# A change to a kernel

A Trainium2 kernel in raw Bass. Each change is traced through the code before it is run; then its result is given, and at the end why.

## The inputs

From the reference program:

~~~python
D_MODEL = 1024
BATCH = 1
SEQ = 512
DEPTH = 1
GRID_W = 64
CTX_LEN = 256
MLA_HEADS = 8
QK_NOPE = 64
QK_ROPE = 32
QK_DIM = QK_NOPE + QK_ROPE
V_DIM = 64
Q_LORA = 384
KV_LORA = 256
ROPE_THETA = 10000.0
Q_BLOCK = 128
F_GROUPS = 4
F_GROUP_DIM = 128
D_F = F_GROUPS * F_GROUP_DIM
OFF_Q = 0
OFF_KV = OFF_Q + Q_LORA
OFF_KPE = OFF_KV + KV_LORA
OFF_F = OFF_KPE + QK_ROPE
OFF_GA = OFF_F + D_F
OFF_GB = OFF_GA + D_MODEL
N_IN = OFF_GB + D_MODEL
N_EXPERTS = 16
D_EXPERT = 512
CAPACITY_FACTOR = 2
EPS = 1e-6
LRU_HEADS = 16
LRU_HEAD_DIM = 64
D_LRU = LRU_HEADS * LRU_HEAD_DIM
SC_GROUPS = 8
SC_GROUP_DIM = 64
D_SC = SC_GROUPS * SC_GROUP_DIM
D_MIX = D_LRU + D_SC
D_IN = 2 * D_LRU + 3 * D_SC
LRU_CONV_WIDTH = 4
SC_CONV_WIDTH = 3
RG_C = 8.0
D_FF = 3 * D_MODEL
FFN_CONV_WIDTH = 3
_drawn_inputs = setup_inputs
def setup_inputs(seed=0):
    out = dict(first_inputs(seed))
    for name, value in second_inputs(seed + 1).items():
        if name != "x":
            out[name + "_2"] = value
    return out
def setup_inputs(seed=0):
    import zlib
    import numpy as np
    out = dict(_drawn_inputs(seed))
    spreads = {}
    factors = {'ctx': 5.746,
     'c_ctx': 4.001,
     'b_mod': 3.425,
     'norm1_g': 8.0,
     'q_a_norm_g': 8.0,
     'kv_a_norm_g': 8.0,
     'w_q_up': 3.367,
     'q_norm_g': 8.0,
     'k_norm_g': 8.0,
     'norm2_g': 7.982,
     'norm1_g_2': 3.651,
     'lru_ba_2': 64.0,
     'lru_bx_2': 64.0,
     'norm2_g_2': 22.408,
     'final_g_2': 7.484,
     'lru_conv_b_2': 8.0}
    for name, (base, spread) in spreads.items():
        noise = np.random.default_rng([zlib.crc32(name.encode()), seed]).standard_normal(out[name].shape)
        drawn = base * np.exp(spread * noise) if base else spread * noise
        out[name] = __import__('jax').numpy.asarray(drawn.astype(out[name].dtype))
    for name, factor in factors.items():
        out[name] = (out[name] * factor).astype(out[name].dtype)
    return out
~~~

## The kernel

This version passes the check below. Parts that the changes do not touch are left out, as marked.

~~~python
import concourse.bass as bass
from concourse import mybir
from contextlib import ExitStack
F32 = mybir.dt.float32
F32R = mybir.dt.float32r
I32 = mybir.dt.int32
ALU = mybir.AluOpType
ACT = mybir.ActivationFunctionType
AX = mybir.AxisListType
P = 128
T = 512
TC = 256
TK = T + TC
D = 1024
KD = D // P
EPS = 1e-6
H = 8
# ... lines 18 to 24 left out
TT = T // P
# ... lines 26 to 29 left out
PAIRS = NE // 2
LRU = 8
SC = 4
FF = 3072 // P
QUARTERS = 4
FQ = FF // QUARTERS
# ... lines 36 to 42 left out
B = 128
# ... lines 44 to 58 left out
        self.at = {}
    def add(self, *name):
        assert name not in self.at, name
        self.at[name] = len(self.at)
# ... lines 63 to 68 left out
        self.tiles = Order()
        self.bank, self.freed, self.prev = [], [], []
# ... lines 71 to 75 left out
    def phase(self, nb):
        self.nb, self.start = nb, len(self.tiles)
# ... lines 78 to 92 left out
    def freed_count(self, t):
        return self.freed[t][1]
def section_start(name, split_only):
    n = 0
    for s, k, split in SECTIONS:
# ... lines 98 to 103 left out
    for _, k, split in SECTIONS:
# ... lines 105 to 110 left out
SPLIT0 = {s: section_start(s, True) for s, _, sp in SECTIONS if sp}
RAW_N = {s: sum(k for _, k, _ in SECTIONS[:i]) for i, (s, _, _) in enumerate(SECTIONS)}
RAW0 = {s: section_start(s, False) for s, _, sp in SECTIONS}
LAST_SPLIT = SPLIT0["w_in_2"]
# ... lines 115 to 119 left out
def blocks(base, first, count, width=B):
    return range(base + first // CH, base + (first + count * width - 1) // CH + 1)
# ... lines 122 to 163 left out
SPLITS = split_steps()
# ... lines 165 to 172 stand in the diff
    for g in range(4):
# ... lines 174 to 249 left out
    def combine(i, j):
# ... lines 251 to 257 left out
    for i in range(PAIRS):
# ... lines 259 to 269 left out
        p.add("act_t", i, by=("act_t_done", i + 1), bank=2)
# ... lines 271 to 295 stand in the diff
    p.phase(5)
    for q in range(QUARTERS):
# ... lines 298 to 303 left out
PLAN = make_plan()
TILE = PLAN.tiles
LAST = PLAN.last_user
NSPLIT = len(RAW_OF_SPLIT)
def split_due(c):
    n = RAW_OF_SPLIT[c] - NRAW
# ... lines 310 to 316 stand in the diff
SPLIT_DUE = [split_due(c) for c in range(NSPLIT)]
FFN0 = TILE["ff_g", 0, 0]
FFN_TILES = 2 * FQ + KD
FFN_CHUNKS = 9
def build(nc, stream, cols_d, x_d, ctx_d, router_d, wab_d, rope_d, rot_d, dftc_d, ident_d, iota_d, out):
    with ExitStack() as ctx:
        base = 16512
        def at(name, kb, shape, dt=F32):
            return nc.alloc_sbuf_tensor_at(name, shape, dt, offset=base + int(kb * 1024))
        def sem(name):
            return ctx.enter_context(nc.semaphore(name))
# ... lines 328 to 331 left out
        R = 80
        x1 = at("x1", R + 96, [P, KD, T])
        cols = at("cols", R + 122.75, [P, NCOLS])
        mod = at("mod", R + 124.25, [P, 48, 2])
# ... lines 336 to 349 left out
        h_hi = at("h_hi", R + 0, [P, KD, T], F32R)
        h_lo = at("h_lo", R + 16, [P, KD, T], F32R)
# ... lines 352 to 401 left out
        m_hi = at("m_hi", R + 0, [P, KD, T], F32R)
# ... lines 403 to 408 stand in the diff
        h2t = at("h2t", R + 56, [P, TT, D])
# ... lines 410 to 418 left out
        slots = at("slots", R + 118, [NE, T])
# ... lines 420 to 425 left out
        aff_m = at("aff_m", R + 122.5625, [P, TT])
# ... lines 427 to 439 stand in the diff
        sc_c = at("sc_c", R + 112, [P, T])
        sc_cx = at("sc_cx", R + 114, [P, T])
        sc_acc = at("sc_acc", R + 116, [P, T])
# ... lines 443 to 458 stand in the diff
        ex_used = sem("ex_used")
# ... lines 460 to 464 left out
        freed_act = sem("freed_act")
        freed_dve = sem("freed_dve")
        hi_done = sem("hi_done")
        lo_done = sem("lo_done")
# ... lines 469 to 473 left out
        modb_done = sem("modb_done")
# ... lines 475 to 480 left out
        sq_done = sem("sq_done")
        sq_summed = sem("sq_summed")
        pre_done = sem("pre_done")
# ... lines 484 to 490 left out
        resid_done = sem("resid_done")
# ... lines 492 to 494 left out
        bc_full = sem("bc_full")
# ... lines 496 to 504 left out
        silu_e = sem("silu_e")
        act_done = sem("act_done")
        act_t_done = sem("act_t_done")
        conv_done = sem("conv_done")
        a_sq_done = sem("a_sq_done")
# ... lines 510 to 517 left out
        sp_done = sem("sp_done")
# ... lines 519 to 528 stand in the diff
        def bank(*name):
            return psum[:, PLAN.bank[TILE[name]], :]
        def full(eng, *name):
            eng.wait_ge(tile_full, TILE[name] + 1)
        @block.sync
        def _(sp):
# ... lines 535 to 547 left out
            def refill(n):
                split, k = CHUNKS[n - NRAW]
# ... lines 550 to 562 left out
                    sp.wait_ge(tile_full, LAST["split", LAST_SPLIT - NHL + (m - NRAW) // 2] + 1)
# ... lines 564 to 573 left out
        def _(pool):
            nc.gpsimd.memset(ones[:], 1.0).then_inc(ones_done, 1)
            def lo(c, slot, raw_slot):
# ... lines 577 to 582 stand in the diff
                for t in range(TT):
# ... lines 584 to 610 left out
            def modulation_b():
# ... lines 612 to 614 left out
                def chunk(i, c):
                    slot = (n + c) % NRAW
                    pool.wait_ge(raw_full[slot], i * 16 + 16 * ((n + c) // NRAW + 1))
                    for m in range(2):
                        w = raw[:, slot, m * KD * B:(m + 1) * KD * B].rearrange("p (k c) -> p k c", k=KD)
                        ins = nc.gpsimd.tensor_tensor(w, w, x_cond, ALU.mult)
# ... lines 621 to 641 left out
        def _(pe):
            mm = nc.tensor.matmul
            seen = [0]
            def open_tile(*name):
                t = TILE[name]
                prev = PLAN.prev[t]
                if prev is not None:
                    pe.wait_ge(freeing[PLAN.freed[prev][0]], PLAN.freed_count(prev))
                return psum[:, PLAN.bank[t], :]
            def weights(base, off, width):
                c, o = base + off // CH, off % CH
                assert o + width <= CH
                if c + 1 > seen[0]:
                    pe.wait_ge(w_lo_done, c + 1)
                    seen[0] = c + 1
                return w_hi[:, c % NHL, o:o + width], w_lo[:, c % NHL, o:o + width]
            def mm3(o, w, x, start, stop):
                mm(o, w[0], x[0], start=start, stop=False)
                mm(o, w[0], x[1], start=False, stop=False)
                return mm(o, w[1], x[0], start=False, stop=stop)
            def done(ins):
                ins.then_inc(tile_full, 1)
            def project(o, base, off, width, ks, x_of):
                for i, k in enumerate(ks):
                    last = mm3(o, weights(base, off + i * width, width), x_of(k), i == 0, i == len(ks) - 1)
                return last
# ... lines 668 to 671 left out
                o = open_tile("mod", g)
# ... lines 673 to 691 left out
            def columns(o, at, src, tiles, rows=P, start=True, stop=True):
                for t in range(tiles):
                    last = mm(o[:, at + t:at + t + 1], src[:, t * P:(t + 1) * P], one[0:rows, :],
                              start=start and t == 0, stop=stop, skip_group_check=True)
                return last
            def broadcast(o, at, tiles, rows=P):
                for t in range(tiles):
                    last = mm(o[0:rows, t * P:(t + 1) * P], rcol[:, at + t:at + t + 1].to_broadcast([P, rows]), ident[:],
                              start=True, stop=True)
                return last
            rcols = [0]
            def wait_rcol():
                rcols[0] += 1
                pe.wait_ge(rcol_done, rcols[0])
# ... lines 706 to 715 left out
            o, o2 = open_tile("bc_x"), open_tile("bc_c")
            wait_rcol()
            done(broadcast(o, 0, TT))
            done(broadcast(o2, TT, 2))
# ... lines 720 to 732 stand in the diff
# ... lines 733 to 735 left out
            pe.wait_ge(lo_done, SPLITS["hc", KD - 1] + 1)
# ... lines 737 to 869 left out
            project_two((open_tile("attn_o", 0), open_tile("attn_o", 1)),
                        lambda i, k: weights(SPLIT0["wo"], (i * 4 + k) * B, B), att_x, SPLITS["attn", 0], 4)
# ... lines 872 to 884 stand in the diff
                        lambda i, k: weights(SPLIT0["w_out"], (i * 8 + k) * B, B), merged_x, SPLITS["m", 0])
# ... lines 886 to 893 stand in the diff
# ... lines 894 to 927 left out
                o = open_tile("gates", i)
# ... lines 929 to 938 left out
                o = open_tile("combine", i, j)
# ... lines 940 to 961 left out
            for i in range(PAIRS):
# ... lines 963 to 967 left out
                o = open_tile("gate_e", i)
# ... lines 969 to 993 left out
                for half in range(2):
                    o = open_tile("ye", i, half)
                    for c in range(2):
                        last = two_blocks(o, a_of, m0 + 8 + 2 * half + c, 2 * c, FE)
# ... lines 998 to 1006 stand in the diff
                    o = open_tile(name, j)
# ... lines 1008 to 1038 stand in the diff
                if t < 0:
                    pe.wait_ge(resid_done, q * KD + RES2 + t + KD + 1)
                elif t < 2 * FQ:
# ... lines 1042 to 1048 stand in the diff
                    if c + 1 > got[0]:
                        pe.wait_ge(w_lo_done, q * FFN_CHUNKS + ffc + c + 1)
                        got[0] = c + 1
# ... lines 1052 to 1058 stand in the diff
                        bank_free(q, t + 1)
                        for k in range(FQ):
                            pe.wait_ge(lo_done, q * FQ + SPLITS["ff", 0, k] + 1)
# ... lines 1062 to 1069 left out
                    bank_free(q, t)
# ... lines 1071 to 1088 stand in the diff
            nsplit = [0]
            def split_weights(t):
# ... lines 1091 to 1100 left out
            def take(*name):
                split_weights(TILE[name])
                full(act, *name)
                return bank(*name)
            def hi(dst, src, **kw):
                A(dst, src, ACT.Identity if "bias" in kw else ACT.Copy, **kw).then_inc(hi_done, 1)
            pres = [0]
            def hi_of_pre(dst, src, **kw):
                pres[0] += 1
                act.wait_ge(pre_done, pres[0])
                hi(dst, src, **kw)
# ... lines 1112 to 1210 left out
            for j in range(KD):
                split_weights(TILE["attn_o", j])
                if j >= 1:
# ... lines 1214 to 1228 stand in the diff
            for j in range(KD):
                act.wait_ge(h2_pre, j + 1)
                A(h2[:, j, :], h2[:, j, :], ACT.Identity, bias=mod[:, 3 * KD + j, 0:1]).then_inc(h2_done, 1)
# ... lines 1232 to 1248 left out
            for i in range(PAIRS):
# ... lines 1250 to 1252 left out
                A(gate_s[:], bank("gate_e", i), ACT.Silu).then_inc(silu_e, 1)
# ... lines 1254 to 1268 stand in the diff
                    act.wait_ge(lru_b_done, j)
                A(e_i[:], take("lru_i", j), ACT.Sigmoid, bias=col("lru_bx_2", j)).then_inc(freed_act, 1)
                act.wait_ge(freed_act, PLAN.freed_count(TILE["lru_r", j]))
                A(lru_v[:, j, :], lru_a[:, j, :], ACT.Tanh, scale=c8[:, j:j + 1]).then_inc(av_done, 1)
            def lru_decay():
                for j in range(LRU):
                    A(lru_a[:, j, :], lru_a[:, j, :], ACT.Exp, scale=nc8[:, j:j + 1]).then_inc(act_seq, 1)
# ... lines 1276 to 1282 stand in the diff
            act.wait_ge(sp_done, 1)
# ... lines 1284 to 1302 stand in the diff
                hi(ysc_hi[:, j, :], sc_y[:])
# ... lines 1304 to 1324 stand in the diff
            assert pres[0] == pf
            for q in range(QUARTERS):
# ... lines 1327 to 1333 stand in the diff
                        A(acc[:, g % 2, :], o, ACT.Copy, scale=wcol).then_inc(acc_done, 1)
                    act.wait_ge(accg_done, g + 1)
                    A(ff_gl[:, g % 2, :], acc_g[:, g % 2, :], ACT.Gelu_apprx_tanh).then_inc(glu_done, 1)
                    act.wait_ge(pre_done, pf + g + 1)
                    if i == 0 and q >= 1:
                        full(act, "ff_o", q - 1, KD - 1)
# ... lines 1340 to 1346 stand in the diff
        @block.vector
        def _(dve):
            V = nc.vector
            n = [0]
            def link(ins):
                n[0] += 1
                ins.then_inc(dve_seq, 1)
                dve.wait_ge(dve_seq, n[0])
            def pre_(ins):
                ins.then_inc(pre_done, 1)
            def lo(dst, src, hi_part, *name):
                dve.wait_ge(hi_done, SPLITS[name] + 1)
                return V.tensor_tensor(dst, src, hi_part.bitcast(F32), ALU.subtract)
            def take(*name):
                full(dve, *name)
                return bank(*name)
            def free(ins):
                ins.then_inc(freed_dve, 1)
# ... lines 1365 to 1367 left out
                free(V.tensor_tensor(mod[:, 4 * g:4 * g + 4, :], take("mod", g)[:, 0:8].rearrange("p (m c) -> p m c", c=2),
                                     b, ALU.add))
# ... lines 1370 to 1393 left out
            def modulation_x(c):
                dve.wait_ge(raw_full[c % NRAW], 16 * (c // NRAW + 1))
                for k in range(KD):
# ... lines 1397 to 1399 left out
                    else:
                        ins = V.scalar_tensor_tensor(out=macc_x[:, c, :], in0=w, scalar=s, in1=macc_x[:, c, :],
# ... lines 1402 to 1421 left out
            def norm(count, pre_of, mk_pre, mk_lo):
                for j in range(count + 1):
                    if j < count:
                        pre_(mk_pre(j))
                    if j >= 1:
                        mk_lo(j - 1).then_inc(lo_done, 1)
            def mk0(src, a, r, w):
                def f(j):
                    if j >= 2:
                        dve.wait_ge(lo_done, SPLITS[w, j - 2] + 1)
                    elif w == "hc":
                        dve.wait_ge(lo_done, SPLITS["h", KD - 2 + j] + 1)
                    return V.scalar_tensor_tensor(out=pre[:, j % 2, 0:src.shape[2]], in0=src[:, j, :], scalar=a[:, j:j + 1],
                                                  in1=r, op0=ALU.mult, op1=ALU.mult)
                return f
            def lo0(dst, hi_t, i, w, width):
                def f(j):
                    dve.wait_ge(hi_done, SPLITS[w, j] + 1)
                    return V.scalar_tensor_tensor(out=dst[:, j, :], in0=pre[:, j % 2, 0:width], scalar=mod[:, j, i:i + 1],
                                                  in1=hi_t[:, j, :].bitcast(F32), op0=ALU.add, op1=ALU.subtract)
# ... lines 1442 to 1555 left out
            def residual(j, name, base, scale=None):
                o = take(*name)
                if scale is None:
                    ins = V.tensor_tensor(x1[:, j, :], o, x1[:, j, :], ALU.add)
                else:
                    ins = V.scalar_tensor_tensor(out=x1[:, j, :], in0=o, scalar=scale, in1=x1[:, j, :],
                                                 op0=ALU.mult, op1=ALU.add)
                ins.then_inc(resid_done, 1)
            nrms = [0]
            def inverse():
# ... lines 1566 to 1577 stand in the diff
            lg = take("logits")[:, 0:TT * NE].rearrange("p (t e) -> p t e", t=TT)
            link(V.tensor_reduce(aff_m[:], lg, AX.X, ALU.max))
            V.tensor_tensor(aff[:], lg, aff_m[:].unsqueeze(2).to_broadcast([P, TT, NE]), ALU.subtract).then_inc(logit_max, 1)
# ... lines 1581 to 1604 left out
            def combined(i, j):
                residual(j, ("combine", i, j), 0, mod[:, 5 * KD + j, 0:1])
# ... lines 1607 to 1617 left out
            for i in range(PAIRS):
# ... lines 1619 to 1637 left out
                for half in range(2):
                    dve.wait_ge(hi_done, SPLITS["ye", i, half] + 1)
                    w = slice(half * T, half * T + T)
# ... lines 1641 to 1661 stand in the diff
# ... lines 1662 to 1669 left out
# ... lines 1670 to 1677 stand in the diff
                u = conv_u[:, j % 3, :]
                tap = lambda k: col("lru_conv_w_2", k * LRU + j)
# ... lines 1680 to 1684 left out
                V.scalar_tensor_tensor(out=u[:, 3:T], in0=o[:, 0:T - 3], scalar=tap(0), in1=u[:, 3:T],
                                       op0=ALU.mult, op1=ALU.add).then_inc(conv_done, 1)
            def lru_gates(j):
                dve.wait_ge(freed_act, PLAN.freed_count(TILE["lru_i", j]))
# ... lines 1689 to 1706 stand in the diff
                link(V.tensor_scalar(sc_acc[:], sc_cx[:], tap(2), None, ALU.mult))
                for k in (1, 0):
# ... lines 1709 to 1714 stand in the diff
                dve.wait_ge(lo_done, SPLITS["y_sc", j] + 1)
# ... lines 1716 to 1718 left out
            for j in range(LRU):
                dve.wait_ge(mult_done, j + 1)
                link(V.tensor_tensor(lru_b[:, j, :], lru_b[:, j, :], lru_v[:, j, :], ALU.mult))
# ... lines 1722 to 1739 stand in the diff
                    if i < FQ:
                        g = q * FQ + i
# ... lines 1742 to 1747 stand in the diff
# ... lines 1748 to 1757 left out
                    if i >= 1:
                        g = q * FQ + i - 1
# ... lines 1760 to 1766 stand in the diff
def kernel(**inputs):
# ... lines 1768 to 1772 left out
    def tiles(w, m=B):
# ... lines 1774 to 1784 left out
    norm = 1.0 / np.sqrt(T * P)
# ... lines 1786 to 1804 left out
    mod = tiles(w_mod)
# ... lines 1806 to 1828 left out
    w2 = a["w_in_2"][0]
# ... lines 1830 to 1879 left out
~~~

## The check

Each version is built for the chip and then run in the instruction-level simulator with its race detector on. The run must end, and the outputs must be finite and agree with the reference within bounds. A version can fail by a data race, a semaphore race, a deadlock, NaN or inf, wrong values, a read of memory that it has not written, or a refusal by the build. The simulator fills memory that was never written with NaN and refuses most reads of bytes that still belong to an earlier tile.

## Change 1, to the kernel above

~~~diff
--- before.py
+++ after.py
@@ -165,8 +165,10 @@
 GROUPS = PAIRS // 2
 RES2 = 2 * KD + PAIRS * KD
 PRE_Q = 2 * KD + QL + KL
-PRE_SC = PRE_Q + 2 * H + 2 * KD
-PRE_FF = PRE_SC + SC + LRU + KD
+PRE_SC = PRE_Q + 2 * H + KD
+PRE_FF = PRE_SC + SC + LRU
+GATES_AFTER = {3: (0,), 4: (1, 2), 5: (3,), 6: (4,), 7: (5,)}
+GATES_LAST = (6, 7)
 def make_plan():
     p = Plan()
     s1 = SPLIT0["s1"]
@@ -271,25 +273,27 @@
         xe(i, 1)
         for half in range(2):
             p.add("ye", i, half, by=("lo_done", SPLITS["ye", i, half] + 1), bank=3 + half)
-    p.phase(6)
     for j in range(KD):
-        p.add("combine", PAIRS - 1, j, by=("resid_done", RES2 - KD + j + 1))
+        p.add("combine", PAIRS - 1, j, by=("resid_done", RES2 - KD + j + 1), bank=(0, 1, 2, 5)[j % 4])
     w = SPLIT0["w_in_2"]
+    def lru_gates(i):
+        p.add("lru_r", i, by="act")
+        p.add("lru_i", i, by="act")
     for j in range(LRU):
-        p.add("lru_x", j, by=("conv_done", j + 1), split=blocks(w, j * 8 * B, 8))
-        if j >= 2:
-            p.add("lru_r", j - 2, by="act")
-            p.add("lru_i", j - 2, by="act")
+        if j == 2:
+            p.phase(6)
+        p.add("lru_x", j, by=("conv_done", j + 1), split=blocks(w, j * 8 * B, 8), bank=3 + j if j < 2 else None)
+        for i in GATES_AFTER.get(j, ()):
+            lru_gates(i)
     for j in range(SC):
-        p.add("sc_c", j, by="act", split=blocks(w, (LRU + 3 * j) * 8 * B, 8))
+        p.add("sc_c", j, split=blocks(w, (LRU + 3 * j) * 8 * B, 8))
         if j == 0:
-            for i in (LRU - 2, LRU - 1):
-                p.add("lru_r", i, by="act")
-                p.add("lru_i", i, by="act")
+            for i in GATES_LAST:
+                lru_gates(i)
         p.add("sc_x", j, split=blocks(w, (LRU + 3 * j + 1) * 8 * B, 8))
         p.add("sc_b", j, by=("pre_done", PRE_SC + j + 1), split=blocks(w, (LRU + 3 * j + 2) * 8 * B, 8))
     for j in range(LRU):
-        p.add("lru_gate", j, by="act", split=blocks(w, (LRU + 3 * SC + j) * 8 * B, 8))
+        p.add("lru_gate", j, by=("gl_in", j + 1), split=blocks(w, (LRU + 3 * SC + j) * 8 * B, 8))
     for j in range(KD):
         p.add("mix_o", j, by=("resid_done", RES2 + j + 1), split=blocks(SPLIT0["w_out_2"], j * 12 * B, 12))
     w = SPLIT0["ffn"]
@@ -310,7 +314,7 @@
     due = [LAST["split", c - NHL] + 1] if c >= NHL else [0]
     due += [LAST["raw", k] + 1 for sp, k in CHUNKS[:max(n + 1, 0)] if not sp]
     if c >= SPLIT0["w_in_2"]:
-        due.append(TILE["ye", PAIRS - 1, 1] + 1)
+        due.append(TILE["gate_e", PAIRS - 1] + 1)
     if SPLIT0["wo"] <= c < SPLIT0["w_in_2"]:
         due.append(TILE["sT", H - 1, 3 if c == SPLIT0["wo"] else 5])
     return max(due)
@@ -403,6 +407,7 @@
         m_lo = at("m_lo", R + 16, [P, KD, T], F32R)
         m_tmp = at("m_tmp", R + 42, [P, 2, T])
         sq = at("sq", R + 48, [P, 2, T])
+        sq_2 = at("sq_2", R + 48, [P, 4, T])
         h2 = at("h2", R + 80, [P, KD, T])
         h2t_hi = at("h2t_hi", R + 16, [P, TT, D], F32R)
         h2t_lo = at("h2t_lo", R + 32, [P, TT, D], F32R)
@@ -427,13 +432,15 @@
         aff_s = at("aff_s", R + 122.59375, [P, TT])
         top8 = at("top8", R + 122.625, [NE, 8])
         affs = at("affs", R + 116, [P, TT, 2 * NE], F32R)
-        lru_a = at("lru_a", R + 32, [P, LRU, T])
+        lru_a = at("lru_a", R + 0, [P, LRU, T])
         lru_v = at("lru_v", R + 48, [P, LRU, T])
         lru_b = at("lru_b", R + 64, [P, LRU, T])
-        g_pre = at("g_pre", R + 80, [P, 2, T])
+        b_hi = at("b_hi", R + 16, [P, KD, T], F32R)
+        b_lo = at("b_lo", R + 32, [P, KD, T], F32R)
         conv_u = at("conv_u", R + 84, [P, 3, T])
         e_i = at("e_i", R + 90, [P, T])
-        a_sq = at("a_sq", R + 118, [P, 2, T])
+        a_sq = [at("a_sq0", R + 118, [P, T]), at("a_sq1", R + 90, [P, T])]
+        rstd_s = at("rstd_s", R + 120, [P, T])
         wab = at("wab", R + 112, [P, 2, LRU, P])
         ysc_hi = at("ysc_hi", R + 80, [P, SC, T], F32R)
         ysc_lo = at("ysc_lo", R + 88, [P, SC, T], F32R)
@@ -443,16 +450,16 @@
         sc_y = at("sc_y", R + 94, [P, T])
         gl = at("gl", R + 112, [P, 2, T])
         y_pre = at("y_pre", R + 116, [P, 2, T])
-        ylru_hi = at("ylru_hi", R + 32, [P, LRU, T], F32R)
+        ylru_hi = at("ylru_hi", R + 0, [P, LRU, T], F32R)
         ylru_lo = at("ylru_lo", R + 64, [P, LRU, T], F32R)
-        ff_hi = at("ff_hi", R + 32, [P, FQ, T], F32R)
-        ff_lo = at("ff_lo", R + 44, [P, FQ, T], F32R)
-        acc_g = at("acc_g", R + 56, [P, 2, T])
-        acc_u = at("acc_u", R + 60, [P, 2, T])
-        ff_gl = at("ff_gl", R + 64, [P, 2, T])
-        ff_pre = at("ff_pre", R + 68, [P, 2, T])
-        sq_last = at("sq_last", R + 72, [P, 2, T])
-        y_out = at("y_out", R + 0, [P, KD, T])
+        ff_hi = at("ff_hi", R + 48, [P, FQ, T], F32R)
+        ff_lo = at("ff_lo", R + 60, [P, FQ, T], F32R)
+        acc_g = at("acc_g", R + 0, [P, 2, T])
+        acc_u = at("acc_u", R + 4, [P, 2, T])
+        ff_gl = at("ff_gl", R + 8, [P, 2, T])
+        ff_pre = at("ff_pre", R + 12, [P, 2, T])
+        sq_last = at("sq_last", R + 80, [P, 4, T])
+        y_out = at("y_out", R + 16, [P, KD, T])
         psum = nc.alloc_psum_tensor("psum", [P, 8, T], F32)
         raw_full = [sem(f"raw_full{i}") for i in range(NRAW)]
         ex_full = [sem(f"ex_full{i}") for i in range(NEX)]
@@ -519,10 +526,14 @@
         y_done = sem("y_done")
         out_done = sem("out_done")
         z_done = sem("z_done")
+        gl_in = sem("gl_in")
+        gl_done = sem("gl_done")
+        ffz_done = sem("ffz_done")
         freeing = {"act": freed_act, "dve": freed_dve, "lo_done": lo_done, "resid_done": resid_done,
                    "qk_raw": qk_raw, "logit_max": logit_max, "act_done": act_done, "conv_done": conv_done,
                    "pre_done": pre_done, "accg_done": accg_done, "accu_done": accu_done,
-                   "modb_done": modb_done, "silu_e": silu_e, "act_t_done": act_t_done}
+                   "modb_done": modb_done, "silu_e": silu_e, "act_t_done": act_t_done,
+                   "gl_in": gl_in}
         block = ctx.enter_context(nc.Block())
         def col(name, j=0, n=1):
             return cols[:, COLS[name] + j:COLS[name] + j + n]
@@ -577,6 +588,8 @@
                 pool.wait_ge(w_hi_done, c + 1)
                 if LAST_SPLIT <= c < LAST_SPLIT + NHL:
                     pool.wait_ge(ex_used, PAIRS * EX_CHUNKS - NEX + NRAW + 2 * (c - LAST_SPLIT) + 2)
+                if c == LAST_SPLIT + 2:
+                    pool.wait_ge(lo_done, SPLITS["g", KD - 1] + 1)
                 nc.gpsimd.tensor_tensor(w_lo[:, slot, :], raw[:, raw_slot, :], w_hi[:, slot, :].bitcast(F32),
                                         ALU.subtract).then_inc(w_lo_done, 1)
             def token_lo():
@@ -720,13 +733,15 @@
             s1 = SPLIT0["s1"]
             hx = lambda k: (h_hi[:, k, :], h_lo[:, k, :])
             hcx = lambda k: (hc_hi[:, k, :], hc_lo[:, k, :])
-            def project_two(o2, w_of, x_of, splits, tiles=KD):
+            def project_two(o2, w_of, x_of, splits, tiles=KD, behind=None):
                 for k in range(tiles):
                     pe.wait_ge(lo_done, (splits + k if isinstance(splits, int) else splits[k]) + 1)
                     for i in range(2):
                         last = mm3(o2[i], w_of(i, k), x_of(k), k == 0, k == tiles - 1)
                         if k == tiles - 1:
                             done(last)
+                    if behind is not None:
+                        behind(k)
             ks = range(KD)
             project_two((open_tile("cq", 0), open_tile("cq", 1)),
                         lambda i, k: weights(s1, S1_QKV + (i * KD + k) * B, B), hx, SPLITS["h", 0])
@@ -872,13 +887,13 @@
             for j in range(2, KD):
                 done(project(open_tile("attn_o", j), SPLIT0["wo"], j * 4 * B, B, range(4), att_x))
             nsums = [0]
-            def sum_squares(j, buf, first, last_one):
+            def sum_squares(j, buf, slots=2):
                 nsums[0] += 1
                 pe.wait_ge(sq_done, SQ0 + nsums[0])
-                columns(psum[:, 7, :], 0, buf[:, j % 2, :], TT, start=first, stop=last_one).then_inc(sq_summed, 1)
-                if last_one:
-                    wait_rcol()
-                    broadcast(psum[:, 6, :], 0, TT).then_inc(bc_full, 1)
+                columns(psum[:, 7, :], 0, buf[:, j % slots, :], TT, start=j == 0, stop=j == KD - 1).then_inc(sq_summed, 1)
+            def rstd_rows():
+                wait_rcol()
+                broadcast(psum[:, 6, :], 0, TT).then_inc(bc_full, 1)
             SQ0 = 2 + QL + 2 * KL
             merged_x = lambda k: (m_hi[:, k, :], m_lo[:, k, :])
             project_two((open_tile("merged", 0), open_tile("merged", 1)),
@@ -886,8 +901,9 @@
             for j in range(1, KD):
                 if j >= 2:
                     done(project(open_tile("merged", j), SPLIT0["w_out"], j * 8 * B, B, ks, merged_x))
-                sum_squares(j - 1, sq, j == 1, False)
-            sum_squares(KD - 1, sq, False, True)
+                sum_squares(j - 1, sq)
+            sum_squares(KD - 1, sq)
+            rstd_rows()
             o = open_tile("logits")
             for k in range(KD):
                 pe.wait_ge(h2_done, k + 1)
@@ -998,9 +1014,6 @@
                     done(last)
             for j in range(KD):
                 combine(PAIRS - 1, j, first=j == 0)
-                if j >= 1:
-                    sum_squares(j - 1, sq, j == 1, False)
-            sum_squares(KD - 1, sq, False, True)
             w2 = SPLIT0["w_in_2"]
             def gates(j):
                 for g, name in enumerate(("lru_r", "lru_i")):
@@ -1008,31 +1021,37 @@
                     if g == 0:
                         pe.wait_ge(conv_done, j + 1)
                     done(mm(o, wab[:, g, j, :], conv_u[:, j % 3, :], start=True, stop=True))
+            bx = lambda k: (b_hi[:, k, :], b_lo[:, k, :])
+            def sums_behind(k):
+                if k >= 1:
+                    sum_squares(k - 1, sq_2, 4)
             project_two((open_tile("lru_x", 0), open_tile("lru_x", 1)),
-                        lambda i, k: weights(w2, (i * KD + k) * B, B), hx, SPLITS["g", 0])
+                        lambda i, k: weights(w2, (i * KD + k) * B, B), bx, SPLITS["g", 0], behind=sums_behind)
+            sum_squares(KD - 1, sq_2, 4)
             for j in range(2, LRU):
-                done(project(open_tile("lru_x", j), w2, j * 8 * B, B, ks, hx))
+                done(project(open_tile("lru_x", j), w2, j * 8 * B, B, ks, bx))
                 if j == 2:
+                    rstd_rows()
+                if j == 3:
                     pe.wait_ge(wab_in, 16)
-                gates(j - 2)
+                for i in GATES_AFTER.get(j, ()):
+                    gates(i)
             for j in range(SC):
                 for i, name in enumerate(("sc_c", "sc_x", "sc_b")):
-                    done(project(open_tile(name, j), w2, (LRU + 3 * j + i) * 8 * B, B, ks, hx))
+                    done(project(open_tile(name, j), w2, (LRU + 3 * j + i) * 8 * B, B, ks, bx))
                     if i == 0 and j == 0:
-                        gates(LRU - 2)
-                        gates(LRU - 1)
+                        for g in GATES_LAST:
+                            gates(g)
             for j in range(LRU):
-                done(project(open_tile("lru_gate", j), w2, (LRU + 3 * SC + j) * 8 * B, B, ks, hx))
+                done(project(open_tile("lru_gate", j), w2, (LRU + 3 * SC + j) * 8 * B, B, ks, bx))
             mix_x = lambda k: (ysc_hi[:, k, :], ysc_lo[:, k, :]) if k < SC else \
                 (ylru_hi[:, k - SC, :], ylru_lo[:, k - SC, :])
             project_two((open_tile("mix_o", 0), open_tile("mix_o", 1)),
                         lambda i, k: weights(SPLIT0["w_out_2"], (i * 12 + k) * B, B), mix_x,
                         [SPLITS["y_sc", k] if k < SC else SPLITS["y_lru", k - SC] for k in range(SC + LRU)], SC + LRU)
-            for j in range(1, KD):
-                if j >= 2:
-                    done(project(open_tile("mix_o", j), SPLIT0["w_out_2"], j * 12 * B, B, range(12), mix_x))
-                sum_squares(j - 1, sq, j == 1, False)
-            sum_squares(KD - 1, sq, False, True)
+            for j in range(2, KD):
+                done(project(open_tile("mix_o", j), SPLIT0["w_out_2"], j * 12 * B, B, range(12), mix_x))
+                sum_squares(j - 2, sq_2, 4)
             ffc = SPLIT0["ffn"]
             def bank_free(q, t):
                 t -= 5
@@ -1042,7 +1061,7 @@
                     pe.wait_ge((accg_done, accu_done)[t % 2], q * FQ + t // 2 + 1)
                 else:
                     pe.wait_ge(resid_done, q * KD + RES2 + KD + t - 2 * FQ + 1)
-            def quarter(q):
+            def quarter(q, behind=lambda t: None):
                 got = [0]
                 def ww(off):
                     c, o = off // CH, off % CH
@@ -1052,7 +1071,8 @@
                     return w_hi[:, (ffc + c) % NHL, o:o + B], w_lo[:, (ffc + c) % NHL, o:o + B]
                 bank_free(q, 0)
                 bank_free(q, 1)
-                project_two((psum[:, 0, :], psum[:, 1, :]), lambda i, k: ww((i * KD + k) * B), hx, SPLITS["g2", 0])
+                project_two((psum[:, 0, :], psum[:, 1, :]), lambda i, k: ww((i * KD + k) * B), bx, SPLITS["g2", 0])
+                behind(1)
                 for t in range(2, FFN_TILES):
                     if t == 2 * FQ:
                         bank_free(q, t)
@@ -1071,18 +1091,30 @@
                     o = psum[:, t % 5, :]
                     if t < 2 * FQ:
                         for k in range(KD):
-                            last = mm3(o, ww((t * KD + k) * B), hx(k), k == 0, k == KD - 1)
+                            last = mm3(o, ww((t * KD + k) * B), bx(k), k == 0, k == KD - 1)
                     else:
                         j = t - 2 * FQ
                         for k in range(FQ):
                             last = mm3(o, ww((2 * FQ * KD + j * FQ + k) * B), (ff_hi[:, k, :], ff_lo[:, k, :]),
                                        k == 0, k == FQ - 1)
                     done(last)
-            with pe.Fori(0, QUARTERS - 1) as q:
+                    behind(t)
+            def norm_behind(t):
+                if t == 1:
+                    sum_squares(KD - 2, sq_2, 4)
+                    sum_squares(KD - 1, sq_2, 4)
+                if t == 2:
+                    rstd_rows()
+            def last_behind(t):
+                if t >= 2 * FQ + 2:
+                    sum_squares(t - 2 * FQ - 2, sq_last, 4)
+            quarter(0, norm_behind)
+            with pe.Fori(1, QUARTERS - 1) as q:
                 quarter(q)
-            quarter(QUARTERS - 1)
-            for j in range(KD):
-                sum_squares(j, sq_last, j == 0, j == KD - 1)
+            quarter(QUARTERS - 1, last_behind)
+            sum_squares(KD - 2, sq_last, 4)
+            sum_squares(KD - 1, sq_last, 4)
+            rstd_rows()
         @block.scalar
         def _(act):
             A = nc.scalar.activation
@@ -1214,15 +1246,17 @@
                     hi_of_pre(m_hi[:, j - 1, :], m_tmp[:, (j - 1) % 2, :])
             hi_of_pre(m_hi[:, KD - 1, :], m_tmp[:, (KD - 1) % 2, :])
             nsq = [0]
-            def residual_squares(names, buf, base):
+            def residual_squares(names, buf, base, slots=2, part=None):
                 for j in range(KD):
                     if names is not None:
                         split_weights(TILE[names + (j,)])
                     act.wait_ge(resid_done, base + j + 1)
-                    if nsq[0] >= 2:
-                        act.wait_ge(sq_summed, nsq[0] - 1)
+                    if part is not None:
+                        hi(b_hi[:, j, :], x1[:, j, :], scale=col(part, j))
+                    if j >= slots:
+                        act.wait_ge(sq_summed, nsq[0] - slots + 1)
                     nsq[0] += 1
-                    A(buf[:, j % 2, :], x1[:, j, :], ACT.Square).then_inc(sq_done, 1)
+                    A(buf[:, j % slots, :], x1[:, j, :], ACT.Square).then_inc(sq_done, 1)
                 if names is not None:
                     split_weights(TILE[names + (KD - 1,)] + 1)
             residual_squares(("merged",), sq, KD)
@@ -1254,15 +1288,14 @@
                 if i // 2 + 1 < GROUPS:
                     dispatched(i // 2 + 1, i % 2 * 2)
                     dispatched(i // 2 + 1, i % 2 * 2 + 1)
+                if i == PAIRS - 1:
+                    split_weights(TILE["ye", i, 0])
                 act.wait_ge(freed_dve, PLAN.freed_count(TILE["gates", i]))
                 for half in range(2):
                     full(act, "ye", i, half)
                     hi(ye_hi[:, i % 2, half * T:half * T + T], bank("ye", i, half), scale=gcol[:, i:i + 1])
-            split_weights(TILE["combine", PAIRS - 1, 0])
             act.dma_start(wab[:], wab_d).then_inc(wab_in, 16)
-            residual_squares(("combine", PAIRS - 1), sq, RES2 - KD)
-            for j in range(KD):
-                hi_of_pre(h_hi[:, j, :], g_pre[:, j % 2, :])
+            residual_squares(("combine", PAIRS - 1), sq_2, RES2 - KD, 4, "norm1_g_2")
             def lru_gates(j):
                 A(lru_a[:, j, :], take("lru_r", j), ACT.Sigmoid, bias=col("lru_ba_2", j)).then_inc(freed_act, 1)
                 if j >= 1:
@@ -1276,7 +1309,7 @@
                     act.wait_ge(act_seq, 4 + j + 1)
                     if j >= 2:
                         act.wait_ge(v_ready, j - 1)
-                    A(a_sq[:, j % 2, :], lru_a[:, j, :], ACT.Square).then_inc(a_sq_done, 1)
+                    A(a_sq[j % 2][:], lru_a[:, j, :], ACT.Square).then_inc(a_sq_done, 1)
                 act.wait_ge(v_ready, LRU)
                 for j in range(LRU):
                     A(lru_v[:, j, :], lru_v[:, j, :], ACT.Sqrt).then_inc(mult_done, 1)
@@ -1284,19 +1317,13 @@
             A(sp_z, sp_z, ACT.Exp, scale=-1.0).then_inc(act_seq, 1)
             for j in range(LRU):
                 split_weights(TILE["lru_x", j])
-                if j >= 2:
-                    lru_gates(j - 2)
+                for i in GATES_AFTER.get(j, ()):
+                    lru_gates(i)
             for j in range(SC):
-                o = take("sc_c", j)
-                if j >= 1:
-                    full(act, "sc_x", j - 1)
-                    act.wait_ge(freed_dve, PLAN.freed_count(TILE["sc_x", j - 1]))
-                else:
-                    full(act, "lru_i", LRU - 1)
-                A(sc_c[:], o, ACT.Copy).then_inc(freed_act, 1)
+                split_weights(TILE["sc_c", j])
                 if j == 0:
-                    lru_gates(LRU - 2)
-                    lru_gates(LRU - 1)
+                    for i in GATES_LAST:
+                        lru_gates(i)
                 split_weights(TILE["sc_x", j])
                 split_weights(TILE["sc_b", j])
                 act.wait_ge(pre_done, PRE_SC + j + 1)
@@ -1304,21 +1331,16 @@
                 if j == 0:
                     lru_decay()
             for j in range(LRU):
-                o = take("lru_gate", j)
-                if j >= 2:
-                    act.wait_ge(pre_done, PRE_SC + SC + j - 1)
-                else:
-                    act.wait_ge(lo_done, SPLITS["y_sc", SC - 1] + 1)
-                A(gl[:, j % 2, :], o, ACT.Gelu_apprx_tanh).then_inc(freed_act, 1)
+                split_weights(TILE["lru_gate", j])
+                act.wait_ge(gl_in, j + 1)
+                A(gl[:, j % 2, :], gl[:, j % 2, :], ACT.Gelu_apprx_tanh).then_inc(gl_done, 1)
                 if j >= 1:
                     act.wait_ge(pre_done, PRE_SC + SC + j)
                     hi(ylru_hi[:, j - 1, :], y_pre[:, (j - 1) % 2, :])
             act.wait_ge(pre_done, PRE_SC + SC + LRU)
             hi(ylru_hi[:, LRU - 1, :], y_pre[:, (LRU - 1) % 2, :])
             pres[0] = PRE_SC + SC + LRU
-            residual_squares(("mix_o",), sq, RES2)
-            for j in range(KD):
-                hi_of_pre(h_hi[:, j, :], ff_pre[:, j % 2, :])
+            residual_squares(("mix_o",), sq_2, RES2, 4, "norm2_g_2")
             nc.scalar.preload_act_table(ACT.Gelu_apprx_tanh)
             cw = COLS["ffn_conv_w_2"]
             pf = PRE_FF
@@ -1327,7 +1349,9 @@
                 for i in range(FQ):
                     g = q * FQ + i
                     for half, name, acc in ((0, "ff_g", acc_g), (1, "ff_u", acc_u)):
-                        o = take(name, q, i)
+                        split_weights(TILE[name, q, i])
+                        o = bank(name, q, i)
+                        act.wait_ge(ffz_done, 2 * g + half + 1)
                         wcol = cols[:, cw + half * 3 * FF + 2 * FF + g:cw + half * 3 * FF + 2 * FF + g + 1]
                         if g >= 2:
                             act.wait_ge(pre_done, pf + g - 1)
@@ -1340,7 +1364,7 @@
                     hi(ff_hi[:, i, :], ff_pre[:, g % 2, :])
                 for j in range(KD):
                     split_weights(TILE["ff_o", q, j])
-            residual_squares(None, sq_last, RES2 + 4 * KD)
+            residual_squares(None, sq_last, RES2 + 4 * KD, 4)
             for j in range(KD):
                 act.wait_ge(y_done, 1 + j)
                 act.dma_start(out[:, j, :], y_out[:, j, :]).then_inc(out_done, 16)
@@ -1566,12 +1590,27 @@
                 nrms[0] += 1
                 dve.wait_ge(sq_summed, nrms[0] * KD)
                 inverse_norms(psum[:, 7, :], TT, [(0, TT, 1.0 / D)], None)
+            def rstd_rows():
                 dve.wait_ge(bc_full, nrms[0])
                 return psum[:, 6, :]
+            def rstd_kept():
+                link(V.tensor_copy(rstd_s[:], rstd_rows()))
+                return rstd_s[:]
+            def residual_parts(name, base, gain, part, scale_of):
+                for j in range(KD + 1):
+                    if j < KD:
+                        residual(j, name + (j,), base, scale_of(j))
+                    if j >= 1:
+                        k = j - 1
+                        dve.wait_ge(hi_done, SPLITS[part, k] + 1)
+                        V.scalar_tensor_tensor(out=b_lo[:, k, :], in0=x1[:, k, :], scalar=col(gain, k),
+                                               in1=b_hi[:, k, :].bitcast(F32), op0=ALU.mult, op1=ALU.subtract)\
+                            .then_inc(lo_done, 1)
             dve.wait_ge(x_again, 16)
             for j in range(KD):
                 residual(j, ("merged", j), KD, mod[:, 2 * KD + j, 0:1])
-            rstd = inverse()
+            inverse()
+            rstd = rstd_rows()
             for j in range(KD):
                 V.scalar_tensor_tensor(out=h2[:, j, :], in0=x1[:, j, :], scalar=a2[:, j:j + 1], in1=rstd,
                                        op0=ALU.mult, op1=ALU.mult).then_inc(h2_pre, 1)
@@ -1641,21 +1680,11 @@
                     V.scalar_tensor_tensor(out=ye_lo[:, i % 2, w], in0=bank("ye", i, half), scalar=gcol[:, i:i + 1],
                                            in1=ye_hi[:, i % 2, w].bitcast(F32), op0=ALU.mult, op1=ALU.subtract)\
                         .then_inc(lo_done, 1)
-            for j in range(KD):
-                combined(PAIRS - 1, j)
             lam = col("lru_lambda_2", 0, LRU)
             link(V.tensor_scalar(sp_s, lam, -1.0, None, ALU.mult))
             V.tensor_tensor(sp_z, lam, sp_s, ALU.max).then_inc(sp_done, 1)
-            rstd = inverse()
-            def gain(src, dst, g, name):
-                def f(j):
-                    if j >= 2:
-                        dve.wait_ge(lo_done, SPLITS[name, j - 2] + 1)
-                    return V.scalar_tensor_tensor(out=dst[:, j % 2, :], in0=src[:, j, :], scalar=col(g, j), in1=rstd,
-                                                  op0=ALU.mult, op1=ALU.mult)
-                return f
-            norm(KD, None, gain(x1, g_pre, "norm1_g_2", "g"),
-                 lambda j: lo(h_lo[:, j, :], g_pre[:, j % 2, :], h_hi[:, j, :], "g", j))
+            residual_parts(("combine", PAIRS - 1), RES2 - KD, "norm1_g_2", "g", lambda j: mod[:, 5 * KD + j, 0:1])
+            inverse()
             dve.wait_ge(act_seq, 4)
             link(V.tensor_scalar(sp_s2, sp_z, 2.0, None, ALU.add))
             link(V.reciprocal(sp_s2, sp_s2))
@@ -1670,8 +1699,10 @@
             link(V.scalar_tensor_tensor(out=sp_p, in0=sp_p, scalar=2.0, in1=sp_s, op0=ALU.mult, op1=ALU.add))
             link(V.tensor_scalar(c8, sp_p, 8.0, None, ALU.mult))
             link(V.tensor_scalar(nc8, sp_p, -8.0, None, ALU.mult))
+            rstd = rstd_kept()
             def lru_conv(j):
                 o = take("lru_x", j)
+                link(V.tensor_tensor(o, o, rstd, ALU.mult))
                 if j >= 3:
                     full(dve, "lru_i", j - 3)
                     dve.wait_ge(lru_b_done, j - 2)
@@ -1689,18 +1720,22 @@
                 V.tensor_tensor(lru_b[:, j, :], e_i[:], conv_u[:, j % 3, :], ALU.mult).then_inc(lru_b_done, 1)
             def lru_decay(j):
                 dve.wait_ge(a_sq_done, j + 1)
-                V.scalar_tensor_tensor(out=lru_v[:, j, :], in0=a_sq[:, j % 2, :], scalar=1.0, in1=lru_v[:, j, :],
+                V.scalar_tensor_tensor(out=lru_v[:, j, :], in0=a_sq[j % 2][:], scalar=1.0, in1=lru_v[:, j, :],
                                        op0=ALU.add, op1=ALU.mult).then_inc(v_ready, 1)
             for j in range(LRU):
                 lru_conv(j)
-                if j >= 2:
-                    lru_gates(j - 2)
+                for i in GATES_AFTER.get(j, ()):
+                    lru_gates(i)
             for j in range(SC):
+                o = take("sc_c", j)
                 if j == 0:
-                    lru_gates(LRU - 2)
-                    lru_gates(LRU - 1)
+                    for i in GATES_LAST:
+                        lru_gates(i)
+                    full(dve, "lru_i", LRU - 1)
+                link(V.tensor_tensor(o, o, rstd, ALU.mult))
+                free(V.tensor_tensor(sc_c[:], o, rstd, ALU.mult))
+                dve.wait_ge(freed_dve, PLAN.freed_count(TILE["sc_c", j]))
                 o = take("sc_x", j)
-                dve.wait_ge(freed_act, PLAN.freed_count(TILE["sc_c", j]))
                 free(V.tensor_tensor(sc_cx[:], o, sc_c[:], ALU.mult))
                 dve.wait_ge(freed_dve, PLAN.freed_count(TILE["sc_x", j]))
                 tap = lambda k: col("sc_conv_w_2", k * SC + j)
@@ -1709,6 +1744,7 @@
                     s = 2 - k
                     link(V.scalar_tensor_tensor(out=sc_acc[:, s:T], in0=sc_cx[:, 0:T - s], scalar=tap(k),
                                                 in1=sc_acc[:, s:T], op0=ALU.mult, op1=ALU.add))
+                link(V.tensor_tensor(sc_acc[:], sc_acc[:], rstd, ALU.mult))
                 o = take("sc_b", j)
                 pre_(V.tensor_tensor(sc_y[:], o, sc_acc[:], ALU.mult))
                 lo(ysc_lo[:, j, :], sc_y[:], ysc_hi[:, j, :], "y_sc", j).then_inc(lo_done, 1)
@@ -1722,18 +1758,18 @@
                 link(V.tensor_tensor_scan(lru_v[:, j, :], lru_a[:, j, :], lru_b[:, j, :], 0.0, ALU.mult, ALU.add))
             for j in range(LRU + 1):
                 if j < LRU:
-                    dve.wait_ge(freed_act, PLAN.freed_count(TILE["lru_gate", j]))
-                    if j >= 2:
-                        dve.wait_ge(lo_done, SPLITS["y_lru", j - 2] + 1)
-                    pre_(V.tensor_tensor(y_pre[:, j % 2, :], lru_v[:, j, :], gl[:, j % 2, :], ALU.mult))
+                    o = take("lru_gate", j)
+                    V.tensor_tensor(gl[:, j % 2, :], o, rstd, ALU.mult).then_inc(gl_in, 1)
                 if j >= 1:
-                    lo(ylru_lo[:, j - 1, :], y_pre[:, (j - 1) % 2, :], ylru_hi[:, j - 1, :], "y_lru", j - 1)\
-                        .then_inc(lo_done, 1)
-            for j in range(KD):
-                residual(j, ("mix_o", j), RES2)
-            rstd = inverse()
-            norm(KD, None, gain(x1, ff_pre, "norm2_g_2", "g2"),
-                 lambda j: lo(h_lo[:, j, :], ff_pre[:, j % 2, :], h_hi[:, j, :], "g2", j))
+                    k = j - 1
+                    dve.wait_ge(gl_done, k + 1)
+                    if k >= 2:
+                        dve.wait_ge(lo_done, SPLITS["y_lru", k - 2] + 1)
+                    pre_(V.tensor_tensor(y_pre[:, k % 2, :], lru_v[:, k, :], gl[:, k % 2, :], ALU.mult))
+                    lo(ylru_lo[:, k, :], y_pre[:, k % 2, :], ylru_hi[:, k, :], "y_lru", k).then_inc(lo_done, 1)
+            residual_parts(("mix_o",), RES2, "norm2_g_2", "g2", lambda j: None)
+            inverse()
+            rstd = rstd_kept()
             cw = COLS["ffn_conv_w_2"]
             for q in range(QUARTERS):
                 for i in range(FQ + 1):
@@ -1742,6 +1778,7 @@
                         for half, name, acc in ((0, "ff_g", acc_g), (1, "ff_u", acc_u)):
                             tap = lambda k: cols[:, cw + half * 3 * FF + k * FF + g:cw + half * 3 * FF + k * FF + g + 1]
                             o = take(name, q, i)
+                            V.tensor_tensor(o, o, rstd, ALU.mult).then_inc(ffz_done, 1)
                             dve.wait_ge(acc_done, 2 * g + half + 1)
                             a = acc[:, g % 2, :]
                             link(V.scalar_tensor_tensor(out=a[:, 1:T], in0=o[:, 0:T - 1], scalar=tap(1), in1=a[:, 1:T],
@@ -1760,7 +1797,8 @@
                         lo(ff_lo[:, i - 1, :], ff_pre[:, g % 2, :], ff_hi[:, i - 1, :], "ff", q, i - 1).then_inc(lo_done, 1)
                 for j in range(KD):
                     residual(j, ("ff_o", q, j), RES2 + (1 + q) * KD)
-            rstd = inverse()
+            inverse()
+            rstd = rstd_rows()
             for j in range(KD):
                 V.scalar_tensor_tensor(out=y_out[:, j, :], in0=x1[:, j, :], scalar=col("final_g_2", j), in1=rstd,
                                        op0=ALU.mult, op1=ALU.mult).then_inc(y_done, 1)
~~~

### Trace

1. Hunks in order.
- Constants: PRE_SC and PRE_FF each lose KD. `GATES_AFTER = {3: (0,), 4: (1, 2), 5: (3,), 6: (4,), 7: (5,)}` and `GATES_LAST = (6, 7)` are new.
- Plan: the last combine gets banks 0,1,2,5; lru_x 0 and 1 get banks 3 and 4; phase(6) begins at lru_x 2; sc_c and lru_gate change their freeing semaphore.
- split_due: w_in_2 chunks become due after gate_e of the last pair.
- Buffers: sq_2, b_hi, b_lo, rstd_s are new; lru_a, a_sq, ylru_hi, the ff buffers, sq_last and y_out move.
- Semaphores: gl_in, gl_done, ffz_done. Pool: a wait on lo_done before w_lo of chunk LAST_SPLIT + 2.
- PE: squares are summed behind projections, the rstd broadcast comes later, gates follow GATES_AFTER, and quarter 0 is peeled.
- ACT: 4-slot squares, b_hi produced from x1, GATES_AFTER order, in-place GELU, ffz_done waits.
- DVE: residual_parts, rstd_kept, scaling after projection, GATES_AFTER order.

2. Does moving rstd past the projection keep the values? lru_x is multiplied by rstd before the convolution. sc_c takes `o*rstd` twice, so sc_cx = c·x·rstd², as (c·rstd)(x·rstd) needs. The convolved product then takes one rstd for sc_b. lru_gate, ff_g and ff_u are scaled before use. The algebra holds.

3. Do the pre_done counts follow? The "g" and "g2" norms each issued KD `pre_` increments, and both are gone. PRE_SC drops 8; PRE_FF drops a second 8 relative to it. `pres[0] = PRE_SC + SC + LRU` equals the new PRE_FF, so the assert holds.

4. Is residual_parts ordered? At k, DVE waits `hi_done >= SPLITS[part, k] + 1`. ACT issued that hi only after `resid_done >= base + k + 1`, so x1[k] has landed before DVE reads it back. In1 is b_hi and in0 is x1, both SBUF at partition 0: legal. Square slot j reuses slot j-4 and waits for `nsq - 4 + 1` sums, the 1-based index of the sum over square j-4. This closes.

5. rstd_s occupies R+120..122; a_sq0 is R+118..120 and a_sq1 is R+90..92, shared with e_i and ysc_lo[1]. Does ACT overwrite e_i early? ACT's decay follows its wait `pre_done >= PRE_SC + 1`, raised by sc_y 0, which DVE issues behind lru_gates(7) and several links. The read of e_i precedes that. DVE's calls of lru_decay are on left-out lines. ACT waits for v_ready before hi(ysc_hi[1]), and ysc_lo[1] waits for that hi, so all but possibly the last such reads precede it.

6. Does the new rstd broadcast hang? DVE's inverse needs sq_summed = 2·KD. PE supplies the eighth sum right after project_two, projects lru_x 2, then waits for rcol. DVE's bc_full wait comes after inverse. lru_x 2 opens bank 0, last held by combine(7,4) and freed by resid_done. No cycle there.

7. DVE LRU loop, first trips. The code is `lru_conv(j)`, then `for i in GATES_AFTER.get(j, ()): lru_gates(i)`.
- j=0: conv 0, no gates. j=1: conv 1, no gates. j=2: conv 2; `GATES_AFTER.get(2, ())` is empty, no gates.
- After three trips DVE has issued no lru_gates, so lru_b_done = 0.

8. j=3: lru_conv(3) takes lru_x 3, scales it, then enters `if j >= 3`. `full(dve, "lru_i", j - 3)` asks for lru_i 0. Can that be met? PE projects lru_x 3, then runs gates(0), needing wab_in, conv_done 1 and a free bank. Nothing printed there needs conv 3, so it can be met.

9. The next line is `dve.wait_ge(lru_b_done, j - 2)`, here lru_b_done >= 1. Who raises it? The printed increment is in DVE's own lru_gates: `V.tensor_tensor(lru_b[:, j, :], e_i[:], conv_u[:, j % 3, :], ALU.mult).then_inc(lru_b_done, 1)`. The first such call is lru_gates(0), placed by `3: (0,)` after lru_conv(3) returns. It stands behind the wait on the same engine's in-order stream. Could ACT raise it? ACT only waits on it, with `act.wait_ge(lru_b_done, j)` for j >= 1. DVE waits for its own later instruction.

10. Was the old order different? It called `lru_gates(j - 2)` after lru_conv(j), so lru_gates(0) followed conv 2 and lru_b_done was 1 by conv 3. The wait protects conv_u slot 3 % 3 = 0, which gates(0) reads as conv_u[0]. It is real and was not moved. The schedule now needs conv_u[0] both kept and overwritten.

11. Consequence: conv_done stays at 3 and nothing later on DVE runs. PE stops when it needs conv 3 or a bank held by an lru_x tile, ACT stops at later waits, and y_done never rises. This happens on every schedule that reaches it.

12. Remaining places: FFN banks at the peeled quarter. Phase 6 has 6 + 16 + 12 + 8 = 42 tiles before mix_o. If banks go round by index mod 6 (the allocator body is left out), mix_o 6 and 7 sit in banks 0 and 1. `bank_free(0, 0)` and `bank_free(0, 1)` wait only for RES2+4 and RES2+5, and sum_squares(5) implies RES2+6. The first FFN matmuls need only lo_done of g2 0, where the old lo_done came after every residual. That would leave bank 1 open to a race with mix_o 7's read, but it lies far behind the hang.

13. gl: DVE fills gl[j%2], ACT waits for gl_in j+1, and DVE waits for gl_done before y_pre. FFN: ACT waits for ffz_done 2g+half+1 and DVE for acc_done. Both handshakes close.

14. Weighing: the lru_b_done wait at j=3 is a self-wait on DVE, certain on every schedule and met before the possible FFN bank race. The forecast is that the run cannot end: a deadlock on the vector engine at lru_conv(3).

Verdict before the run: it deadlocks (chance of passing: 2 in 100).

### Result

The version deadlocked.

~~~text
DeadlockException: Deadlock detected!
simulate(): machine quiescent with 23 timeline(s) still parked — deadlock:
  core 0 I-10350: parked on SemWait { wait: SyncWait { sync_type: semaphore, id: 167, ant_name: Some("lru_b_done"), wait_mode: sem_ge_imm, wait_value: Some(1), wait_reg: None }, receive_overhead_ns: 7 }
  core 0 I-491: parked on SemWait { wait: SyncWait { sync_type: semaphore, id: 120, ant_name: Some("w_lo_done"), wait_mode: sem_ge_imm, wait_value: Some(32), wait_reg: None }, receive_overhead_ns: 0 }
  core 0 I-4992: parked on SemWait { wait: SyncWait { sync_type: semaphore, id: 165, ant_name: Some("conv_done"), wait_mode: sem_ge_imm, wait_value: Some(4), wait_reg: None }, receive_overhead_ns: 12 }
  core 0 I-8271: parked on SemWait { wait: SyncWait { sync_type: semaphore, id: 167, ant_name: Some("lru_b_done"), wait_mode: sem_ge_imm, wait_value: Some(1), wait_reg: None }, receive_overhead_ns: 4 }
  core 0 I-867: parked on SemWait { wait: SyncWait { sync_type: semaphore, id: 119, ant_name: Some("w_hi_done"), wait_mode: sem_ge_imm, wait_value: Some(32), wait_reg: None }, receive_overhead_ns: 35 }
[cut]
~~~

## Trying a fix

Steps 9 and 10: I-10350 is DVE at `lru_conv(3)`, parked on `lru_b_done` 1; I-8271 is ACT's gates; `conv_done` 4 is missing. `GATES_AFTER` needs four `conv_u` slots, free at R+80 to R+88. Step 12's bank slip, likely hidden behind, needs RES2 + KD residuals before quarter 0.

~~~diff
--- before.py
+++ after.py
@@ -438,5 +438,5 @@
         b_hi = at("b_hi", R + 16, [P, KD, T], F32R)
         b_lo = at("b_lo", R + 32, [P, KD, T], F32R)
-        conv_u = at("conv_u", R + 84, [P, 3, T])
+        conv_u = at("conv_u", R + 80, [P, 4, T])
         e_i = at("e_i", R + 90, [P, T])
         a_sq = [at("a_sq0", R + 118, [P, T]), at("a_sq1", R + 90, [P, T])]
@@ -1021,5 +1021,5 @@
                     if g == 0:
                         pe.wait_ge(conv_done, j + 1)
-                    done(mm(o, wab[:, g, j, :], conv_u[:, j % 3, :], start=True, stop=True))
+                    done(mm(o, wab[:, g, j, :], conv_u[:, j % 4, :], start=True, stop=True))
             bx = lambda k: (b_hi[:, k, :], b_lo[:, k, :])
             def sums_behind(k):
@@ -1109,4 +1109,5 @@
                 if t >= 2 * FQ + 2:
                     sum_squares(t - 2 * FQ - 2, sq_last, 4)
+            pe.wait_ge(resid_done, RES2 + KD)
             quarter(0, norm_behind)
             with pe.Fori(1, QUARTERS - 1) as q:
@@ -1704,8 +1705,8 @@
                 o = take("lru_x", j)
                 link(V.tensor_tensor(o, o, rstd, ALU.mult))
-                if j >= 3:
-                    full(dve, "lru_i", j - 3)
-                    dve.wait_ge(lru_b_done, j - 2)
-                u = conv_u[:, j % 3, :]
+                if j >= 4:
+                    full(dve, "lru_i", j - 4)
+                    dve.wait_ge(lru_b_done, j - 3)
+                u = conv_u[:, j % 4, :]
                 tap = lambda k: col("lru_conv_w_2", k * LRU + j)
                 link(V.tensor_scalar(u, o, tap(3), col("lru_conv_b_2", j), ALU.mult, ALU.add))
@@ -1718,5 +1719,5 @@
             def lru_gates(j):
                 dve.wait_ge(freed_act, PLAN.freed_count(TILE["lru_i", j]))
-                V.tensor_tensor(lru_b[:, j, :], e_i[:], conv_u[:, j % 3, :], ALU.mult).then_inc(lru_b_done, 1)
+                V.tensor_tensor(lru_b[:, j, :], e_i[:], conv_u[:, j % 4, :], ALU.mult).then_inc(lru_b_done, 1)
             def lru_decay(j):
                 dve.wait_ge(a_sq_done, j + 1)
~~~

Convolutions 4 to 7 now wait for gates 0 to 3, each placed earlier by `GATES_AFTER`, so the self-wait is gone. The slots end at R+88, below `e_i`, and take the space `g_pre` left; `ysc_hi` overlaps them only after gate 7. The residual wait closes banks 0 and 1 without needing any FFN work. Left-out lines and code never yet reached, chiefly the peeled quarter, remain the risk; passing is likelier than not. Chance of passing: 80 in 100.

The patched version passed the check.

The run confirms that the cycle is gone: the check ends with correct values, though it was not run on a chip. As DVE follows `GATES_AFTER`, conv 3 comes before gates 0, so four slots are needed. By the printed lines, three should do if DVE instead called gates j - 3 just before `lru_conv(j)`, but that rests on the left-out allocator too. The patch cures the deadlock and keeps the order of the gates, for one more slot. The residual wait rests on the left-out allocator and was not tested alone; it gives up overlap of quarter 0's first matmuls with the last residuals.

## Why change 1 failed

The deciding rule, from the code, is that a wait in one engine's stream cannot be met by an increment placed behind it. Before the change, `lru_gates(j - 2)` after each conv from j = 2 put gates 0 ahead of conv 3. The Trainium skill's PSUM page calls the VectorE queue strict FIFO, so a chip would hang too.

The trace in hindsight. The forecast was right, by the real cause; steps 7 to 10 decided it.

Step 5 is weaker than the code allows in "all but possibly the last such reads precede it". `act.wait_ge(v_ready, LRU)` requires all 8 `v_ready` increments before ACT goes on to `hi(ysc_hi[1])`, and `ysc_lo[1]` waits for that hi. All 8 reads precede it.

Step 12 rested on the left-out allocator. With that guess, mix_o 6 in bank 0 is as open as mix_o 7 in bank 1: its read completes at RES2 + 7, and only RES2 + 6 is assured. The failing run stopped earlier, and the patched version waits for RES2 + KD before quarter 0, so no run showed whether the race is there.

To carry over. When a change delays consumer calls in a loop with a rotating buffer, trace the first trip that reuses a slot and check that the release neither stands behind the wait for it on the waiting engine nor depends, through other engines, on anything that does.
